# A change to a kernel

A Trainium2 kernel in Tile. Each change is traced through the code before it is run; then its result is given, and at the end why.

## The inputs

From the reference program:

~~~python
D_MODEL = 1024
BATCH = 1
SEQ = 1024
DEPTH = 2
CHUNK = 64
EPS = 1e-6
M_HEADS = 4
M_V = D_MODEL // 8
M_QK = M_V // 2
M_CONV = 4
G_HEADS = 4
G_V = D_MODEL // 16
G_QK = G_V // 2
G_RANK = 16
G_NORMALIZER = 16.0
R_HEADS = 4
R_V = D_MODEL // 16
R_QK = R_V // 2
ROPE_BASE = 10000.0
MAX_OFFSET = 4096
D_FF = 4 * D_MODEL
M_QK_W = M_HEADS * M_QK
M_V_W = M_HEADS * M_V
G_QK_W = G_HEADS * G_QK
G_V_W = G_HEADS * G_V
R_QK_W = R_HEADS * R_QK
R_V_W = R_HEADS * R_V
MIX = M_V_W + G_V_W + R_V_W
IN_SIZES = (M_QK_W, M_QK_W, M_V_W, M_HEADS, M_HEADS, M_V_W,
            G_QK_W, G_QK_W, G_V_W, G_RANK, G_V_W,
            R_QK_W, R_QK_W, R_V_W, R_V_W)
IN_COLS = sum(IN_SIZES)
kernel_name = 'hybrid_mlstm_gla_retention_sandwich'
_drawn_inputs = setup_inputs
def setup_inputs(seed: int = 0) -> dict:
    key = jax.random.key(seed)
    ks = jax.random.split(key, 20)
    f32 = jnp.float32
    def nrm(k, shape, scale):
        return jax.random.normal(k, shape, f32) * scale
    def gain(k, width):
        return 1.0 + nrm(k, (DEPTH, width), 0.02)
    x = nrm(ks[0], (BATCH, SEQ, D_MODEL), 1.0)
    offsets = jax.random.randint(ks[1], (BATCH, 1), 0, MAX_OFFSET, dtype=jnp.int32)
    positions = (offsets + jnp.arange(SEQ, dtype=jnp.int32)[None, :]).astype(jnp.int32)
    return {
        'x': x,
        'positions': positions,
        'norm_pre_mix': gain(ks[2], D_MODEL),
        'norm_post_mix': gain(ks[3], D_MODEL),
        'norm_pre_ffn': gain(ks[4], D_MODEL),
        'norm_post_ffn': gain(ks[5], D_MODEL),
        'w_in': nrm(ks[6], (DEPTH, D_MODEL, IN_COLS), D_MODEL ** -0.5),
        'mlstm_conv_w': nrm(ks[7], (DEPTH, M_CONV, 2 * M_QK_W), M_CONV ** -0.5),
        'mlstm_i_bias': nrm(ks[8], (DEPTH, M_HEADS), 0.1),
        'mlstm_f_bias': jnp.linspace(3.0, 6.0, M_HEADS, dtype=f32)[None, :] + nrm(ks[9], (DEPTH, M_HEADS), 0.1),
        'mlstm_norm': gain(ks[10], M_V_W),
        'gla_w_up': nrm(ks[11], (DEPTH, G_RANK, G_QK_W), G_RANK ** -0.5),
        'gla_gate_bias': nrm(ks[12], (DEPTH, G_QK_W), 0.1),
        'gla_norm': gain(ks[13], G_V_W),
        'ret_norm': gain(ks[14], R_V_W),
        'w_out': nrm(ks[15], (DEPTH, MIX, D_MODEL), MIX ** -0.5),
        'w_ff1': nrm(ks[16], (DEPTH, D_MODEL, D_FF), D_MODEL ** -0.5),
        'w_ff2': nrm(ks[17], (DEPTH, D_FF, D_MODEL), D_FF ** -0.5),
    }
def setup_inputs(seed=0):
    import zlib
    import numpy as np
    out = dict(_drawn_inputs(seed))
    spreads = {}
    factors = {'norm_pre_ffn': 2.846,
     'norm_post_ffn': 2.947,
     'mlstm_i_bias': 64.0,
     'mlstm_norm': 19.214,
     'gla_norm': 25.9,
     'ret_norm': 26.569,
     'norm_post_mix': 2.947}
    for name, (base, spread) in spreads.items():
        noise = np.random.default_rng([zlib.crc32(name.encode()), seed]).standard_normal(out[name].shape)
        drawn = base * np.exp(spread * noise) if base else spread * noise
        out[name] = __import__('jax').numpy.asarray(drawn.astype(out[name].dtype))
    for name, factor in factors.items():
        out[name] = (out[name] * factor).astype(out[name].dtype)
    return out
~~~

## The kernel

This version passes the check below. Parts that the changes do not touch are left out, as marked.

~~~python
import math
from contextlib import ExitStack
import numpy as np
import concourse.bass as bass
import concourse.tile as tile
from concourse import mybir
from concourse._compat import with_exitstack
F32 = mybir.dt.float32
F32R = mybir.dt.float32r
I32 = mybir.dt.int32
U8 = mybir.dt.uint8
AF = mybir.ActivationFunctionType
ALU = mybir.AluOpType
PSUM = bass.MemoryType.PSUM
DRAM = bass.MemoryType.DRAM
P = 128
D = 1024
T = 1024
DEPTH = 2
KT = D // P
NH = 2
TH = T // NH
NC = TH // P
QT = 256
EPS = 1e-6
DFF = 4 * D
LEVELS = (64, 32, 16, 8, 4, 2, 1)
VW = 516
BIG = 1e30
WPRIO = 6000
XPRIO = 8000
EPRIO = 9000
NPRIO = 2500
PROWS = 114
@with_exitstack
def hybrid_trunk(ctx, tc, a, out):
    nc = tc.nc
    V, S, G, PE = nc.vector, nc.scalar, nc.gpsimd, nc.tensor
    cp = ctx.enter_context(tc.tile_pool(name="cp", bufs=1))
    wp = ctx.enter_context(tc.tile_pool(name="wp", bufs=3))
    up = ctx.enter_context(tc.tile_pool(name="up", bufs=16))
    accp = ctx.enter_context(tc.tile_pool(name="accp", bufs=8))
    tp = ctx.enter_context(tc.tile_pool(name="tp", bufs=4))
    np_ = ctx.enter_context(tc.tile_pool(name="np_", bufs=2))
    m1 = ctx.enter_context(tc.tile_pool(name="m1", bufs=1))
    m2 = ctx.enter_context(tc.tile_pool(name="m2", bufs=2))
    dr = ctx.enter_context(tc.tile_pool(name="dr", bufs=1, space=DRAM))
    pd = ctx.enter_context(tc.tile_pool(name="pd", bufs=2, space=PSUM))
    psc = ctx.enter_context(tc.tile_pool(name="psc", bufs=2, space=PSUM))
    pac = ctx.enter_context(tc.tile_pool(name="pac", bufs=3, space=PSUM))
    ptr = ctx.enter_context(tc.tile_pool(name="ptr", bufs=1, space=PSUM))
    dma = nc.sync.dma_start
    def after(later, earlier):
        tc.add_manual_dep(later.ins, earlier.ins.name,
                          mybir.DependencyInfo(mybir.DependencyClass.Sync, mybir.DependencyReason.DATA), reason="order")
    def behind(later, earlier):
        tc.add_manual_dep(later.ins, earlier.ins.name,
                          mybir.DependencyInfo(mybir.DependencyClass.NoSync, mybir.DependencyReason.DATA), reason="order")
    def const(name, shape, dt=F32):
        t = cp.tile(shape, dt, tag=name, name=name)
        dma(out=t, in_=a[name])
        return t
# ... lines 63 to 65 left out
    ones = cp.tile([P, P], F32, tag="ones", name="ones")
    G.memset(ones, 1.0)
    zeros = cp.tile([P, 1], F32, tag="zeros", name="zeros")
    G.memset(zeros, 0.0)
    epsc = cp.tile([P, 1], F32, tag="epsc", name="epsc")
    G.memset(epsc, EPS)
    onec = cp.tile([P, 1], F32, tag="onec", name="onec")
    G.memset(onec, 1.0)
    hD = [dr.tile([KT, P, TH], F32, tag=f"hD{h}", name=f"hD{h}") for h in range(NH)]
    pre_row = m1.tile([16, P], F32, tag="ge", name="pre_row", bufs=2)
    dma(out=pre_row, in_=a["norm_pre_mix"].rearrange("l (k p) -> (l k) p", p=P))
    prm = cp.tile([P, PROWS], F32, tag="prm", name="prm")
    pps = ptr.tile([P, 512], F32, tag="tr", name="pps0")
    PE.transpose(pps[:, 0:16], pre_row, ident[:16, :16])
    V.tensor_copy(out=prm[:, 0:16], in_=pps[:, 0:16])
    def load_params():
        prow = m1.tile([P, P], F32, tag="ge", name="prow", bufs=2)
        G.memset(prow, 0.0)
        for nm, r, n in (("norm_post_mix", 16, 16), ("norm_pre_ffn", 32, 16), ("norm_post_ffn", 48, 16),
                         ("mlstm_norm", 64, 8), ("gla_norm", 72, 4), ("ret_norm", 76, 4)):
            dma(out=prow[r:r + n, :], in_=a[nm].rearrange("l (k p) -> (l k) p", p=P))
        dma(out=prow[80:112, :], in_=a["mlstm_conv_w"].rearrange("l t (k p) -> (l t k) p", p=P))
        dma(out=prow[112:114, :], in_=a["gla_gate_bias"])
        pps = ptr.tile([P, 512], F32, tag="tr", name="pps1")
        PE.transpose(pps[:, 0:P], prow, ident)
        V.tensor_copy(out=prm[:, 16:PROWS], in_=pps[:, 16:PROWS])
    def pcol(l, key, i):
        if key == "mixn":
            c = 64 + 4 * l + i if i < 4 else 72 + 2 * l + i - 4 if i < 6 else 76 + 2 * l + i - 6
        elif key == "conv":
            c = 80 + 16 * l + i
        elif key == "gbias":
            c = 112 + l
        else:
            c = {"pre_mix": 0, "post_mix": 16, "pre_ffn": 32, "post_ffn": 48}[key] + 8 * l + i
        return prm[:, c:c + 1]
    ibs = cp.tile([4, DEPTH], F32, tag="ibs", name="ibs")
    fbs = cp.tile([4, DEPTH], F32, tag="fbs", name="fbs")
    ib = [ibs[:, l:l + 1] for l in range(DEPTH)]
    fb = [fbs[:, l:l + 1] for l in range(DEPTH)]
    def load_small():
        with nc.allow_non_contiguous_dma(reason="16 biases"):
            dma(out=ibs, in_=a["mlstm_i_bias"].rearrange("l h -> h l"))
            dma(out=fbs, in_=a["mlstm_f_bias"].rearrange("l h -> h l"))
    cosD = dr.tile([P, T], F32, tag="cosD", name="cosD")
    sinD = dr.tile([P, T], F32, tag="sinD", name="sinD")
    def rotary(hold):
        TWO_PI = 2.0 * math.pi
# ... lines 114 to 117 left out
        MAGIC = 12582912.0
        PI_LO = float(np.nextafter(np.float32(math.pi), np.float32(0)))
        halfpi = cp.tile([P, 1], F32, tag="halfpi", name="halfpi")
        G.memset(halfpi, math.pi / 2)
        posi = a["positions"]
        for s0 in range(0, T, 512):
            pi = accp.tile([P, 512], I32, tag="acc", name=f"pi{s0}")
            dma(out=pi, in_=posi[0:1, s0:s0 + 512].to_broadcast([P, 512]))
            ang = accp.tile([P, 512], F32, tag="acc", name=f"ang{s0}")
            conv = V.tensor_copy(out=ang, in_=pi)
# ... lines 128 to 130 left out
            kk = accp.tile([P, 512], F32, tag="acc", name=f"kk{s0}")
# ... lines 132 to 136 left out
            sn = accp.tile([P, 512], F32, tag="acc", name=f"sn{s0}")
# ... lines 138 to 141 left out
            cs = accp.tile([P, 512], F32, tag="acc", name=f"cs{s0}")
# ... lines 143 to 146 left out
    cb = cp.tile([P, 768], F32, tag="c_b", name="c_b")
    lmask, dm, gin = cb[:, 0:128], cb[:, 128:640], cb[:, 640:768]
    lvm = cp.tile([P, len(LEVELS) * 64], U8, tag="lvm", name="lvm")
    def load_masks():
        dma(out=cb, in_=a["c_b"])
        lvf = m1.tile([P, len(LEVELS) * 64], F32, tag="mqk", name="lvf")
        dma(out=lvf, in_=a["c_lvm"])
        V.tensor_copy(out=lvm, in_=lvf)
    def zeroed(name, shape):
        t = cp.tile(shape, F32, tag=name, name=name)
        G.memset(t, 0.0)
        return t
# ... lines 159 to 165 left out
    def wslot(src, n, name):
        with tc.high_priority(offset=WPRIO):
            raw = wp.tile([P, 4, 272], F32, tag="raw", name=f"r_{name}")
            dma(out=raw[:, :, :n], in_=src.rearrange("(k p) c -> p k c", p=P))
            hi = wp.tile([P, 4, 272], F32R, tag="whi", name=f"h_{name}")
            lo = wp.tile([P, 4, 272], F32R, tag="wlo", name=f"l_{name}")
            S.copy(out=hi[:, :, :n], in_=raw[:, :, :n])
            V.tensor_tensor(out=lo[:, :, :n], in0=raw[:, :, :n], in1=hi[:, :, :n].bitcast(F32), op=ALU.subtract)
        return hi, lo
    def mm3(ps, ah, al, bh, bl, start, stop):
        PE.matmul(ps, al, bh, start=start, stop=False)
        PE.matmul(ps, ah, bl, start=False, stop=False)
        PE.matmul(ps, ah, bh, start=False, stop=stop)
    def split(src, name):
        hi = up.tile([P, TH], F32R, tag="uh", name=f"uh_{name}")
        lo = up.tile([P, TH], F32R, tag="ul", name=f"ul_{name}")
        S.copy(out=hi, in_=src)
        V.tensor_tensor(out=lo, in0=src, in1=hi.bitcast(F32), op=ALU.subtract)
        return hi, lo
    def fm_group(w, u, evac, name):
        nk = w.shape[0] // 512
        sl = [wslot(w[512 * k:512 * (k + 1), :], 256, f"{name}_{k}") for k in range(nk)]
        ps = [pd.tile([P, 512], F32, tag="d", name=f"d_{name}_{m}") for m in range(2)]
        for k in range(nk):
            for m in range(2):
                for j in range(4):
                    uh, ul = u[4 * k + j]
                    mm3(ps[m], sl[k][0][:, j, m * P:(m + 1) * P], sl[k][1][:, j, m * P:(m + 1) * P],
                        uh, ul, k == 0 and j == 0, k == nk - 1 and j == 3)
                if k == nk - 1:
                    with tc.high_priority(offset=EPRIO):
                        evac(m, ps[m])
    def tm_group(w, u, evac, name):
        n = w.shape[1]
        sl = [wslot(w[512 * k:512 * (k + 1), :], n, f"{name}_{k}") for k in range(2)]
        for c in range(NC):
            ps = pd.tile([P, 512], F32, tag="d", name=f"d_{name}_{c}")
            for kt in range(KT):
                uh, ul = u[kt]
                cs = slice(c * P, (c + 1) * P)
                wh, wl = sl[kt // 4]
                mm3(ps[:, :n], uh[:, cs], ul[:, cs], wh[:, kt % 4, :n], wl[:, kt % 4, :n], kt == 0, kt == KT - 1)
            with tc.high_priority(offset=EPRIO):
                evac(c, ps)
    def sumsq_add(ss, sq, first, eng=V):
        if first:
            return sq
        eng.tensor_tensor(out=ss, in0=ss, in1=sq, op=ALU.add)
        return ss
    def newton(r, v):
        V.tensor_tensor(out=v, in0=v, in1=r, op=ALU.mult)
        V.tensor_tensor(out=v, in0=v, in1=r, op=ALU.mult)
        V.tensor_scalar(out=v, in0=v, scalar1=-0.5, scalar2=1.5, op0=ALU.mult, op1=ALU.add)
        V.tensor_tensor(out=r, in0=r, in1=v, op=ALU.mult)
    def rstd_of(ss, name):
        ps = psc.tile([P, 512], F32, tag="sc", name=f"nps_{name}")
        PE.matmul(ps, ones, ss, start=True, stop=True)
        v = np_.tile([P, TH], F32, tag="nt", name=f"nv_{name}", bufs=3)
        V.tensor_scalar(out=v, in0=ps, scalar1=1.0 / D, scalar2=EPS, op0=ALU.mult, op1=ALU.add)
        r = ss
        S.activation(out=r, in_=v, func=AF.Ln)
        S.activation(out=r, in_=r, func=AF.Exp, scale=-0.5)
        newton(r, v)
        return r
    def square_sum(tiles, name):
        ss = None
        for kt in range(KT):
            if kt == 0:
                ss = np_.tile([P, TH], F32, tag="ss", name=f"ss_{name}", bufs=3)
                S.activation(out=ss, in_=tiles[0], func=AF.Square)
            else:
                sq = np_.tile([P, TH], F32, tag="nt", name=f"sq_{name}_{kt}", bufs=3)
                S.activation(out=sq, in_=tiles[kt], func=AF.Square)
                G.tensor_tensor(out=ss, in0=ss, in1=sq, op=ALU.add)
        return ss
    def pre_norm(h, l, key, name):
        r = rstd_of(square_sum(h, name), name)
        u = []
        for kt in range(KT):
            w = np_.tile([P, TH], F32, tag="nt", name=f"w_{name}_{kt}", bufs=3)
            V.scalar_tensor_tensor(out=w, in0=h[kt], scalar=pcol(l, key, kt), in1=r, op0=ALU.mult, op1=ALU.mult)
            u.append(split(w, f"{name}_{kt}"))
        return u
    def post_norm(half, acc, ss, l, key, name, store):
        r = rstd_of(ss, name)
        for kt in range(KT):
            hl = tp.tile([P, TH], F32, tag="hl", name=f"hl_{name}_{kt}", bufs=2)
            dma(out=hl, in_=hD[half][kt])
            V.tensor_tensor(out=acc[kt], in0=acc[kt], in1=r, op=ALU.mult)
            V.scalar_tensor_tensor(out=acc[kt], in0=acc[kt], scalar=pcol(l, key, kt), in1=hl, op0=ALU.mult, op1=ALU.add)
            if store:
                dma(out=hD[half][kt], in_=acc[kt])
        return acc
    class Proj:
        def __init__(self, l, half):
            n = f"{l}{half}"
            self.l, self.half, self.n = l, half, n
            self.fm = dr.tile([8, P, TH], F32, tag=f"pf{n}", name=f"pf{n}")
            self.v = dr.tile([TH, D], F32, tag=f"pv{n}", name=f"pv{n}")
            self.gate = dr.tile([8, P, TH], F32, tag=f"pg{n}", name=f"pg{n}")
            self.y = dr.tile([8, P, TH], F32, tag=f"py{n}", name=f"py{n}")
            self.gi = dr.tile([2, 2, 4, QT], F32, tag=f"gi{n}", name=f"gi{n}")
            self.gst = m2.tile([P, NC, 80], F32, tag="gst", name=f"gst{n}")
            G.memset(self.gst, 0.0)
    def gate_evac(pj, t0, silu):
        def f(m, ps):
            t = t0 + m
            nm = f"g{pj.n}_{t}"
            x = tp.tile([P, TH], F32, tag="tmp", name=f"gx_{nm}")
            S.copy(out=x, in_=ps)
            z = tp.tile([P, TH], F32, tag="tmp", name=f"gz_{nm}")
            S.activation(out=z, in_=x, func=AF.Abs)
            S.activation(out=z, in_=z, func=AF.Exp, scale=-1.0)
            S.activation(out=z, in_=z, func=AF.Ln, bias=onec)
            V.scalar_tensor_tensor(out=z, in0=x, scalar=0.0, in1=z, op0=ALU.min, op1=ALU.subtract)
            S.activation(out=z, in_=z, func=AF.Exp)
            gc = pcol(pj.l, "mixn", t)
            if silu:
                V.scalar_tensor_tensor(out=z, in0=x, scalar=gc, in1=z, op0=ALU.mult, op1=ALU.mult)
            else:
                V.tensor_scalar(out=z, in0=z, scalar1=gc, scalar2=None, op0=ALU.mult)
            dma(out=pj.gate[t], in_=z)
        return f
    def in_groups(pj, u):
        l = pj.l
        w = a["w_in"][l]
        def fm(c0, t0):
            def ev(m, ps):
                x = tp.tile([P, TH], F32, tag="tmp", name=f"px{pj.n}_{t0 + m}")
                S.copy(out=x, in_=ps)
                dma(out=pj.fm[t0 + m], in_=x)
            return lambda: fm_group(w[:, c0:c0 + 256], u, ev, f"in{pj.n}_{c0}")
        def tm(c0, c1, v0, extra=()):
            def ev(c, ps):
                x = tp.tile([P, 256], F32, tag="tmp", name=f"pv{pj.n}_{c0}_{c}")
                S.copy(out=x, in_=ps[:, :256])
                dma(out=pj.v[c * P:(c + 1) * P, v0:v0 + 256], in_=x)
                for d0, s0, n in extra:
                    V.tensor_copy(out=pj.gst[:, c, d0:d0 + n], in_=ps[:, s0:s0 + n])
            return lambda: tm_group(w[:, c0:c1], u, ev, f"in{pj.n}_{c0}")
        def gate(c0, t0, silu):
            return lambda: fm_group(w[:, c0:c0 + 256], u, gate_evac(pj, t0, silu), f"in{pj.n}_{c0}")
        main = [tm(768, 1032, 256, ((0, 256, 4), (32, 260, 4))),
                tm(1800, 2072, 512, ((64, 256, 16),)),
                fm(0, 0), fm(256, 2),
                tm(512, 768, 0),
                fm(1544, 4), fm(2328, 6),
                tm(2584, 2840, 768)]
        gates = [gate(1032, 0, False), gate(1288, 2, False), gate(2072, 4, True), gate(2840, 6, True)]
        return main, gates
    mcar = [None]
    def neg_softplus(x, e, name):
        S.activation(out=e, in_=x, func=AF.Abs)
        S.activation(out=e, in_=e, func=AF.Exp, scale=-1.0)
        S.activation(out=e, in_=e, func=AF.Ln, bias=onec[:x.shape[0]])
        V.scalar_tensor_tensor(out=x, in0=x, scalar=0.0, in1=e, op0=ALU.min, op1=ALU.subtract)
    def mixer(pj, prev, q):
        l, half = pj.l, pj.half
        nm = f"{pj.n}{q}"
        t0 = q * QT
        first = half == 0 and q == 0
        c0 = 2 * q
        if first:
            G.memset(Cst, 0.0)
            G.memset(Sg, 0.0)
            G.memset(Sr, 0.0)
        ps = ptr.tile([P, 512], F32, tag="tr", name=f"rt{nm}")
        for c in range(2):
            PE.transpose(ps[:80, c * P:(c + 1) * P], pj.gst[:, c0 + c, :], ident)
        st = m1.tile([36, QT], F32, tag="st", name=f"st{nm}")
        G.memset(st, 0.0)
        it = st[0:4, :]
        V.tensor_scalar(out=it, in0=ps[0:4, :QT], scalar1=ib[l], scalar2=None, op0=ALU.add)
        lf = m1.tile([4, QT], F32, tag="lf", name=f"lf{nm}")
        V.tensor_scalar(out=lf, in0=ps[32:36, :QT], scalar1=fb[l], scalar2=None, op0=ALU.add)
        gw = m1.tile([16, QT + P], F32, tag="ga", name=f"ga{nm}")
        dma(out=gw[:, QT:], in_=a["gla_w_up"][l])
        V.tensor_copy(out=gw[:, :QT], in_=ps[64:80, :QT])
        b = m1.tile([4, QT], F32, tag="b", name=f"b{nm}")
        neg_softplus(lf, b, nm)
        for c in range(2):
            cs = slice(c * P, (c + 1) * P)
            V.tensor_tensor_scan(out=b[:, cs], data0=lf[:, cs], data1=zeros[:4, :].to_broadcast([4, P]), initial=0.0, op0=ALU.add, op1=ALU.add)
        m = m2.tile([4, QT + 1], F32, tag="m", name=f"m{nm}")
        if first:
            G.memset(m[:, 0:1], 0.0)
        else:
            V.tensor_copy(out=m[:, 0:1], in_=mcar[0][:, QT:QT + 1])
        V.tensor_tensor_scan(out=m[:, 1:], data0=lf, data1=it, initial=m[:, 0:1], op0=ALU.add, op1=ALU.max)
        mcar[0] = m
        gi = m1.tile([4, 2, QT], F32, tag="gi", name=f"gi{nm}")
        V.tensor_tensor(out=gi[:, 0, :], in0=m[:, 1:], in1=b, op=ALU.subtract)
        gv = gi.rearrange("h g (c t) -> h g c t", c=2)
        V.tensor_tensor(out=gv[:, 1], in0=m[:, 0:QT].rearrange("h (c t) -> h c t", c=2)[:, :, 0:1].to_broadcast([4, 2, P]),
                        in1=gv[:, 0], op=ALU.subtract)
        S.activation(out=gi[:, 1, :], in_=gi[:, 1, :], func=AF.Exp)
        dma(out=pj.gi[q].rearrange("g h t -> h g t"), in_=gi)
        V.tensor_tensor(out=it, in0=it, in1=b, op=ALU.subtract)
        S.activation(out=st[32:36, :], in_=m[:, 1:], func=AF.Exp, scale=-1.0)
        ps = ptr.tile([P, 512], F32, tag="tr", name=f"st{nm}")
        for c in range(2):
            PE.transpose(ps[:, c * 36:(c + 1) * 36], st[:, c * P:(c + 1) * P], ident[:36, :36])
        gT = m1.tile([P, 2, 36], F32, tag="gT", name=f"gT{nm}")
        V.tensor_copy(out=gT, in_=ps[:, :72].rearrange("p (c k) -> p c k", c=2))
        cv = m1.tile([P, 4, QT + 4], F32, tag="cv", name=f"cv{nm}")
        src = pj.fm.rearrange("k p t -> p k t")
        if q == 0:
            if prev is None:
                G.memset(cv[:, :, 0:3], 0.0)
            else:
                dma(out=cv[:, :, 0:3], in_=prev.fm.rearrange("k p t -> p k t")[:, 0:4, TH - 3:TH])
            dma(out=cv[:, :, 3:QT + 3], in_=src[:, 0:4, 0:QT])
        else:
            dma(out=cv[:, :, 0:QT + 3], in_=src[:, 0:4, t0 - 3:t0 + QT])
        mqk = m1.tile([P, 4, QT], F32, tag="mqk", name=f"mqk{nm}")
        for k in range(4):
            for t in range(4):
                wc = pcol(l, "conv", 4 * t + k)
                if t == 0:
                    V.tensor_scalar(out=mqk[:, k, :], in0=cv[:, k, 0:QT], scalar1=wc, scalar2=None, op0=ALU.mult)
                else:
                    V.scalar_tensor_tensor(out=mqk[:, k, :], in0=cv[:, k, t:t + QT], scalar=wc, in1=mqk[:, k, :],
                                           op0=ALU.mult, op1=ALU.add)
        z = cv[:, :, 0:QT]
        S.activation(out=z, in_=mqk, func=AF.Abs)
        S.activation(out=z, in_=z, func=AF.Exp, scale=-1.0)
        S.activation(out=z, in_=z, func=AF.Ln, bias=onec)
        V.scalar_tensor_tensor(out=z, in0=mqk, scalar=0.0, in1=z, op0=ALU.min, op1=ALU.subtract)
        S.activation(out=z, in_=z, func=AF.Exp)
        V.tensor_tensor(out=mqk[:, 0:2, :], in0=mqk[:, 0:2, :], in1=z[:, 0:2, :], op=ALU.mult)
        V.scalar_tensor_tensor(out=mqk[:, 2:4, :], in0=mqk[:, 2:4, :], scalar=64 ** -0.5, in1=z[:, 2:4, :], op0=ALU.mult, op1=ALU.mult)
        gqk = m1.tile([P, 2, QT], F32, tag="gqk", name=f"gqk{nm}")
        dma(out=gqk, in_=src[:, 4:6, t0:t0 + QT])
        gq, gk = gqk[:, 0, :], gqk[:, 1, :]
        V.tensor_scalar(out=gq, in0=gq, scalar1=float(np.float32(32 ** -0.5)), scalar2=None, op0=ALU.mult)
        ps = psc.tile([P, 512], F32, tag="sc", name=f"la{nm}")
        PE.matmul(ps[:, :QT], gw[:, QT:], gw[:, :QT], start=True, stop=True)
        la = m1.tile([P, QT], F32, tag="qe", name=f"la{nm}")
        S.activation(out=la, in_=ps[:, :QT], func=AF.Identity, bias=pcol(l, "gbias", 0))
        ge = m1.tile([P, QT], F32, tag="ge", name=f"ge{nm}", bufs=2)
        neg_softplus(la, ge, nm)
        B = m1.tile([P, QT], F32, tag="B", name=f"B{nm}")
        for c in range(2):
            cs = slice(c * P, (c + 1) * P)
            V.tensor_tensor_scan(out=B[:, cs], data0=la[:, cs], data1=zeros.to_broadcast([P, P]), initial=0.0, op0=ALU.add, op1=ALU.add)
        qk = m1.tile([P, QT], F32, tag="ge", name=f"qk{nm}", bufs=2)
        V.tensor_tensor(out=qk, in0=gq, in1=gk, op=ALU.mult)
        ps = psc.tile([P, 512], F32, tag="sc", name=f"dd{nm}")
        for c in range(2):
            PE.matmul(ps[:, 4 * c:4 * c + 4], qk[:, c * P:(c + 1) * P], hsel, start=True, stop=True)
        dd = m1.tile([P, 8], F32, tag="dd", name=f"dd{nm}")
        V.tensor_copy(out=dd, in_=ps[:, :8])
        Pg = m1.tile([P, 2, 4, P], F32, tag="Pg", name=f"Pg{nm}")
        Pg8 = Pg.rearrange("p c h t -> p (c h) t")
        G.tensor_tensor(out=Pg8, in0=ident.unsqueeze(1).to_broadcast([P, 8, P]), in1=dd.unsqueeze(2).to_broadcast([P, 8, P]), op=ALU.mult)
        def level_operands(li, s):
            nb = QT // (2 * s)
            Bv = B.rearrange("p (n w s) -> p n w s", w=2, s=s)
            ref = Bv[:, :, 0, s - 1:s].to_broadcast([P, nb, s])
            e = m1.tile([P, QT], F32, tag="ge", name=f"e{nm}_{s}", bufs=2)
            ev = e.rearrange("p (n w s) -> p n w s", w=2, s=s)
            V.tensor_tensor(out=ev[:, :, 0, :], in0=ref, in1=Bv[:, :, 0, :], op=ALU.subtract)
            V.tensor_tensor(out=ev[:, :, 1, :], in0=Bv[:, :, 1, :], in1=ref, op=ALU.subtract)
            S.activation(out=e, in_=e, func=AF.Exp, scale=1.0 / 16.0)
            qb, kb = Qg[li % 2], Kg[li % 2]
            gqv = gq.rearrange("p (n w s) -> p n w s", w=2, s=s)
            gkv = gk.rearrange("p (n w s) -> p n w s", w=2, s=s)
            for h in range(4):
                hs = slice(32 * h, 32 * h + 32)
                V.tensor_tensor(out=qb[hs, h, :].rearrange("p (n s) -> p n s", s=s), in0=gqv[hs, :, 1, :], in1=ev[hs, :, 1, :], op=ALU.mult)
            return V.tensor_tensor(out=kb.rearrange("p (n w s) -> p n w s", w=2, s=s)[:, :, 0, :], in0=gkv[:, :, 0, :], in1=ev[:, :, 0, :], op=ALU.mult)
        ready = level_operands(0, LEVELS[0])
        for li, s in enumerate(LEVELS):
            qb, kb = Qg[li % 2], Kg[li % 2]
            if li + 1 < len(LEVELS):
                ready = level_operands(li + 1, LEVELS[li + 1])
            ps = psc.tile([P, 512], F32, tag="sc", name=f"gs{nm}_{s}")
            for c in range(2):
                mm = PE.matmul(ps[:, c * 256:(c + 1) * 256], kb[:, c * P:(c + 1) * P], qb[:, :, c * 64:(c + 1) * 64], start=True, stop=True)
                if c == 0 and li + 1 < len(LEVELS):
                    behind(mm, ready)
            n2 = 64 // s
            V.copy_predicated(out=Pg.rearrange("p c h (n w s) -> p (c h) n w s", w=2, s=s)[:, :, :, 1, :],
                              mask=lvm[:, li * 64:(li + 1) * 64].rearrange("p (n s) -> p n s", s=s).unsqueeze(1).to_broadcast([P, 8, n2, s]),
                              data=ps.rearrange("p (k n s) -> p k n s", k=8, s=s))
        E1 = m1.tile([P, QT], F32, tag="E1", name=f"E1{nm}")
        S.activation(out=E1, in_=B, func=AF.Exp, scale=1.0 / 16.0)
        kd = m1.tile([P, QT], F32, tag="kd", name=f"kd{nm}")
        Bc = B.rearrange("p (c t) -> p c t", c=2)
        V.tensor_tensor(out=kd.rearrange("p (c t) -> p c t", c=2), in0=Bc[:, :, P - 1:P].to_broadcast([P, 2, P]), in1=Bc, op=ALU.subtract)
        S.activation(out=kd, in_=kd, func=AF.Exp, scale=1.0 / 16.0)
        V.tensor_tensor(out=kd, in0=kd, in1=gk, op=ALU.mult)
        qe = m1.tile([P, QT], F32, tag="qe", name=f"qe{nm}")
        V.tensor_tensor(out=qe, in0=gq, in1=E1, op=ALU.mult)
        rqk = m1.tile([P, 2, QT], F32, tag="rqk", name=f"rqk{nm}")
        dma(out=rqk, in_=src[:, 6:8, t0:t0 + QT])
        ct = m1.tile([P, 2, QT], F32, tag="k2", name=f"ct{nm}", bufs=3)
        g0 = half * TH + t0
        dma(out=ct[:, 0, :], in_=cosD[:, g0:g0 + QT])
        dma(out=ct[:, 1, :], in_=sinD[:, g0:g0 + QT])
        rot = m1.tile([P, 2, QT], F32, tag="k2", name=f"rot{nm}", bufs=3)
        V.stream_shuffle(out=rot, in_=rqk, mask=[(i + 16) % 32 for i in range(32)])
        V.tensor_tensor(out=rqk, in0=rqk, in1=ct[:, 0:1, :].to_broadcast([P, 2, QT]), op=ALU.mult)
        V.tensor_tensor(out=rot, in0=rot, in1=ct[:, 1:2, :].to_broadcast([P, 2, QT]), op=ALU.mult)
        V.tensor_tensor(out=rqk, in0=rqk, in1=rot, op=ALU.add)
        for c in range(2):
            cn = f"{nm}{c}"
            cs = slice(c * P, (c + 1) * P)
            tok = t0 + c * P
            vt = m2.tile([P, 1028], F32, tag="vt", name=f"vt{cn}")
            vm = vt[:, 0:VW].rearrange("p (h e) -> p h e", h=4)
            G.memset(vm[:, :, 128:129], 1.0)
            dma(out=vm[:, :, 0:128], in_=pj.v[tok:tok + P, 0:512].rearrange("t (h e) -> t h e", h=4))
            dma(out=vt[:, VW:], in_=pj.v[tok:tok + P, 512:1024])
            Gb = m1.tile([P, 4, P], F32, tag="k2", name=f"Gb{cn}", bufs=3)
            dma(out=Gb, in_=pj.gi[q, 0][:, cs].unsqueeze(0).to_broadcast([P, 4, P]))
            isb = m1.tile([P, 2, P], F32, tag="isb", name=f"isb{cn}")
            for hh in range(2):
                dma(out=isb[64 * hh:64 * hh + 64], in_=pj.gi[q, 1].rearrange("(r x) t -> x r t", x=2)[hh, :, cs].unsqueeze(0).to_broadcast([64, 2, P]))
            for hh in range(2):
                hs = slice(64 * hh, 64 * hh + 64)
                S.copy(out=Qm.rearrange("p (r x) t -> p r x t", x=2)[hs, :, hh, :], in_=mqk[hs, 0:2, cs])
            psm = psc.tile([P, 512], F32, tag="sc", name=f"ms{cn}")
            for r in range(2):
                PE.matmul(psm[:, r * 256:(r + 1) * 256], mqk[:, 2 + r, cs], Qm[:, 2 * r:2 * r + 2, :], start=True, stop=True)
            E = m1.tile([P, 4, P], F32, tag="E", name=f"E{cn}", bufs=3)
            wk = m2.tile([P, 4], F32, tag="wk", name=f"wk{cn}")
            for h in range(4):
                V.scalar_tensor_tensor(out=E[:, h, :], in0=Gb[:, h, :], scalar=gT[:, c, h:h + 1], in1=lmask, op0=ALU.subtract, op1=ALU.max)
            S.activation(out=E, in_=E, func=AF.Exp, scale=-1.0)
            V.tensor_copy(out=wk, in_=E[:, :, P - 1:P].rearrange("p h o -> p (h o)"))
            Pm = E
            V.tensor_tensor(out=Pm, in0=psm.rearrange("p (h t) -> p h t", h=4), in1=E, op=ALU.mult)
            qi = m1.tile([P, 2, P], F32, tag="qi", name=f"qi{cn}")
            V.tensor_tensor(out=qi, in0=mqk[:, 0:2, cs], in1=isb, op=ALU.mult)
            num = []
            for r in range(2):
                pn = pac.tile([P, 512], F32, tag="ac", name=f"mn{cn}_{r}")
                PE.matmul(pn[:, 0:258], qi[:, r, :], Cst[:, r, :], start=True, stop=False)
                for x in range(2):
                    h = 2 * r + x
                    PE.matmul(pn[:, x * 129:(x + 1) * 129], Pm[:, h, :], vm[:, h, :], start=False, stop=x == 1)
                num.append(pn)
            ps = ptr.tile([P, 512], F32, tag="tr", name=f"mk{cn}")
            for r in range(2):
                PE.transpose(ps[:, r * P:(r + 1) * P], mqk[:, 2 + r, cs], ident)
            kw = m1.tile([P, 4, 64], F32, tag="kt_", name=f"kw{cn}")
            V.tensor_tensor(out=kw, in0=ps[:, 0:256].rearrange("p (h d) -> p h d", h=4), in1=wk.unsqueeze(2).to_broadcast([P, 4, 64]), op=ALU.mult)
            for r in range(2):
                ps = ptr.tile([P, 512], F32, tag="tr", name=f"mu{cn}_{r}")
                PE.matmul(ps[:, 0:258], kw[:, 2 * r:2 * r + 2, :], vt[:, r * 258:(r + 1) * 258], start=True, stop=True)
                for x in range(2):
                    hs = slice(64 * x, 64 * x + 64)
                    es = slice(129 * x, 129 * x + 129)
                    V.scalar_tensor_tensor(out=Cst[hs, r, es], in0=Cst[hs, r, es], scalar=isb[hs, r, P - 1:P], in1=ps[hs, es], op0=ALU.mult, op1=ALU.add)
            for h in range(4):
                hs = slice(32 * h, 32 * h + 32)
                S.copy(out=Qr[hs, h, :], in_=rqk[hs, 0, cs])
            psr = psc.tile([P, 512], F32, tag="sc", name=f"rs{cn}")
            PE.matmul(psr, rqk[:, 1, cs], Qr, start=True, stop=True)
            Pr = m1.tile([P, 4, P], F32, tag="E", name=f"Pr{cn}", bufs=3)
            V.tensor_tensor(out=Pr, in0=psr.rearrange("p (h t) -> p h t", h=4), in1=dm.rearrange("p (h t) -> p h t", h=4), op=ALU.mult)
            qg = m1.tile([P, P], F32, tag="qg", name=f"qg{cn}")
            V.tensor_tensor(out=qg, in0=rqk[:, 0, cs], in1=gin, op=ALU.mult)
            gr = pac.tile([P, 512], F32, tag="ac", name=f"gr{cn}")
            PE.matmul(gr[:, 0:256], qe[:, cs], Sg, start=True, stop=False)
            for h in range(4):
                PE.matmul(gr[:, 64 * h:64 * h + 64], Pg[:, c, h, :], vt[:, VW + 64 * h:VW + 64 * h + 64], start=False, stop=False)
            PE.matmul(gr[:, 256:512], qg, Sr, start=False, stop=False)
            for h in range(4):
                PE.matmul(gr[:, 256 + 64 * h:256 + 64 * h + 64], Pr[:, h, :], vt[:, VW + 256 + 64 * h:VW + 256 + 64 * h + 64], start=False, stop=h == 3)
            ps = ptr.tile([P, 512], F32, tag="tr", name=f"gk{cn}")
            PE.transpose(ps[:, 0:P], kd[:, cs], ident)
            PE.transpose(ps[:, P:2 * P], rqk[:, 1, cs], ident)
            kt_ = m1.tile([P, 2, P], F32, tag="kt_", name=f"kt{cn}")
            V.tensor_copy(out=kt_[:, 0, :], in_=ps[:, 0:P])
            V.tensor_tensor(out=kt_[:, 1, :].rearrange("p (h d) -> p h d", h=4), in0=ps[:, P:2 * P].rearrange("p (h d) -> p h d", h=4),
                            in1=gout[:, 0:4].unsqueeze(2).to_broadcast([P, 4, 32]), op=ALU.mult)
            ps = ptr.tile([P, 512], F32, tag="tr", name=f"gu{cn}")
            PE.matmul(ps[:, 0:256], kt_[:, 0, :], vt[:, VW:VW + 256], start=True, stop=True)
            PE.matmul(ps[:, 256:512], kt_[:, 1, :], vt[:, VW + 256:VW + 512], start=True, stop=True)
            for h in range(4):
                hs = slice(32 * h, 32 * h + 32)
                es = slice(64 * h, 64 * h + 64)
                V.scalar_tensor_tensor(out=Sg[hs, es], in0=Sg[hs, es], scalar=E1[hs, c * P + P - 1:c * P + P], in1=ps[hs, es], op0=ALU.mult, op1=ALU.add)
                V.scalar_tensor_tensor(out=Sr[hs, es], in0=Sr[hs, es], scalar=gout[hs, 4:5],
                                       in1=ps[hs, 256 + 64 * h:256 + 64 * h + 64], op0=ALU.mult, op1=ALU.add)
            sst = m2.tile([P, 12], F32, tag="sst", name=f"sst{cn}")
            y = [m2.tile([P, 4, P], F32, tag="yt", name=f"y{cn}{g}") for g in range(2)]
            rd = m2.tile([P, 8], F32, tag="rd", name=f"rd{cn}")
            for r in range(2):
                for x in range(2):
                    h = 2 * r + x
                    S.activation(out=y[0][:, h, :], in_=num[r][:, 129 * x:129 * x + 128], func=AF.Square, accum_out=sst[:, h:h + 1])
                den = num[r][:, 128:258:129]
                rr = rd[:, 2 * r:2 * r + 2]
                V.scalar_tensor_tensor(out=rr, in0=den, scalar=-1.0, in1=gT[:, c, 32 + 2 * r:34 + 2 * r], op0=ALU.mult, op1=ALU.max)
                V.tensor_tensor(out=rr, in0=den, in1=rr, op=ALU.max)
            V.reciprocal(out=rd[:, 4:8], in_=rd[:, 0:4])
            for h in range(8):
                S.activation(out=y[1][:, h // 2, 64 * (h % 2):64 * (h % 2) + 64], in_=gr[:, 64 * h:64 * h + 64], func=AF.Square, accum_out=sst[:, 4 + h:5 + h])
            V.scalar_tensor_tensor(out=sst[:, 0:4], in0=sst[:, 0:4], scalar=0.5, in1=rd[:, 4:8], op0=ALU.mult, op1=ALU.mult)
            V.tensor_tensor(out=sst[:, 0:4], in0=sst[:, 0:4], in1=rd[:, 4:8], op=ALU.mult)
            V.tensor_scalar(out=sst, in0=sst, scalar1=1.0 / 64.0, scalar2=EPS, op0=ALU.mult, op1=ALU.add)
            sc = m2.tile([P, 12], F32, tag="scl", name=f"scl{cn}")
            S.activation(out=sc, in_=sst, func=AF.Ln)
            S.activation(out=sc, in_=sc, func=AF.Exp, scale=-0.5)
            V.tensor_tensor(out=sst, in0=sst, in1=sc, op=ALU.mult)
            V.tensor_tensor(out=sst, in0=sst, in1=sc, op=ALU.mult)
            V.tensor_scalar(out=sst, in0=sst, scalar1=-0.5, scalar2=1.5, op0=ALU.mult, op1=ALU.add)
            V.tensor_tensor(out=sc, in0=sc, in1=sst, op=ALU.mult)
            V.tensor_tensor(out=sc[:, 0:4], in0=sc[:, 0:4], in1=rd[:, 4:8], op=ALU.mult)
            for r in range(2):
                V.tensor_tensor(out=y[0][:, 2 * r:2 * r + 2, :], in0=num[r][:, 0:258].rearrange("p (x e) -> p x e", x=2)[:, :, 0:128],
                                in1=sc[:, 2 * r:2 * r + 2].unsqueeze(2).to_broadcast([P, 2, P]), op=ALU.mult)
            V.tensor_tensor(out=y[1].rearrange("p k (x e) -> p (k x) e", x=2), in0=gr.rearrange("p (h e) -> p h e", h=8),
                            in1=sc[:, 4:12].unsqueeze(2).to_broadcast([P, 8, 64]), op=ALU.mult)
            for g in range(2):
                gt = m1.tile([P, 4, P], F32, tag="k2", name=f"gt{cn}{g}", bufs=3)
                dma(out=gt, in_=pj.gate.rearrange("k p t -> p k t")[:, 4 * g:4 * g + 4, tok:tok + P])
                ps = ptr.tile([P, 512], F32, tag="tr", name=f"yp{cn}{g}")
                for j in range(4):
                    PE.transpose(ps[:, j * P:(j + 1) * P], y[g][:, j, :], ident)
                V.tensor_tensor(out=gt, in0=ps.rearrange("p (k t) -> p k t", k=4), in1=gt, op=ALU.mult)
                dma(out=pj.y.rearrange("k p t -> p k t")[:, 4 * g:4 * g + 4, tok:tok + P], in_=gt)
    def mixer_tiles(n):
        ts_ = []
        for tag in ("mqk", "cv", "Pg"):
            t = m1.tile([P, 2, TH], F32, tag=tag, name=f"o{n}_{tag}")
            ts_ += [t[:, 0, :], t[:, 1, :]]
        for tag in ("gqk", "rqk"):
            t = m1.tile([P, TH], F32, tag=tag, name=f"o{n}_{tag}")
            ts_.append(t)
        return ts_
    def load_y(pj):
        n = pj.n
        y = []
        for kt in range(KT):
            hi = up.tile([P, TH], F32R, tag="uh", name=f"uh_y{n}_{kt}")
            lo = up.tile([P, TH], F32R, tag="ul", name=f"ul_y{n}_{kt}")
            dma(out=lo.bitcast(F32), in_=pj.y[kt])
            S.copy(out=hi, in_=lo.bitcast(F32))
            V.tensor_tensor(out=lo, in0=lo.bitcast(F32), in1=hi.bitcast(F32), op=ALU.subtract)
            y.append((hi, lo))
        return y
    def out_proj(pj, y, tiles=None):
        l, n = pj.l, pj.n
        acc = []
        ss = np_.tile([P, TH], F32, tag="ss", name=f"sso{n}", bufs=3)
        for g in range(4):
            def ev(m, ps):
                kt = 2 * g + m
                t = tiles[kt] if tiles else accp.tile([P, TH], F32, tag="acc", name=f"o{n}_{kt}")
                V.tensor_copy(out=t, in_=ps)
                acc.append(t)
                block_sq(ss, t, ps, kt)
            fm_group(a["w_out"][l][:, 256 * g:256 * (g + 1)], y, ev, f"out{n}_{g}")
        return acc, ss
    def block_sq(ss, src, ps, kt):
        if kt == 0:
            S.activation(out=ss, in_=src, func=AF.Square)
        else:
            S.activation(out=ps, in_=src, func=AF.Square)
            V.tensor_tensor(out=ss, in0=ss, in1=ps, op=ALU.add)
    def ffn_steps(l, half, u, late=False, done=None):
# ... lines 631 to 633 left out
        NCH = DFF // 512
        def f1(c, g):
            def ev(m, ps):
                f = 2 * g + m
                nm = f"hid{n}_{c}_{f}"
                r = tp.tile([P, TH], F32, tag="tmp", name=f"r_{nm}")
                S.activation(out=r, in_=ps, func=AF.Relu)
                hi = up.tile([P, TH], F32R, tag="uh", name=f"h_{nm}")
                lo = up.tile([P, TH], F32R, tag="ul", name=f"l_{nm}")
                S.activation(out=hi, in_=r, func=AF.Square)
                G.tensor_tensor(out=r, in0=r, in1=r, op=ALU.mult)
                V.tensor_tensor(out=lo, in0=r, in1=hi.bitcast(F32), op=ALU.subtract)
                hid[(c, f)] = (hi, lo)
            col = 512 * c + 256 * g
            fm_group(a["w_ff1"][l][:, col:col + 256], u, ev, f"f1{n}_{c}_{g}")
        def f2(c, g):
            def ev(m, ps):
                kt = 2 * g + m
                if c == 0:
                    t = accp.tile([P, TH], F32, tag="acc", name=f"f{n}_{kt}")
# ... lines 654 to 658 left out
                if c == NCH - 1:
                    if kt == 0:
                        st["ss"] = np_.tile([P, TH], F32, tag="ss", name=f"ssf{n}", bufs=3)
# ... lines 662 to 666 left out
        for c in range(NCH):
            if c + 1 < NCH:
                steps.append(lambda c=c: f1(c + 1, 0))
            if late and c + 2 == NCH:
                steps.append(lambda c=c: f1(c + 1, 1))
            for g in range(4):
                steps.append(lambda c=c, g=g: f2(c, g))
            if c + 1 < NCH and not (late and c + 2 == NCH):
                steps.append(lambda c=c: f1(c + 1, 1))
        return steps, st
    def run(steps):
        for s in steps:
            s()
    x_last = []
    def x_norm(h):
        u = [(up.tile([P, TH], F32R, tag="uh", name=f"uh_x{h}_{kt}"), up.tile([P, TH], F32R, tag="ul", name=f"ul_x{h}_{kt}"))
             for kt in range(KT)]
        for c in range(NC):
            n = f"{h}_{c}"
            cs = slice(c * P, (c + 1) * P)
            xt = m1.tile([P, D], F32, tag="Pg" if c % 2 else "cv", name=f"xin{n}")
            r0 = h * TH + c * P
            with tc.high_priority(offset=XPRIO):
                dma(out=xt, in_=a["x"][0, r0:r0 + P, :])
            pool, tag = (pac, "ac") if c % 2 else (psc, "sc")
            ps = [pool.tile([P, 512], F32, tag=tag, name=f"xps{n}_{g}") for g in range(2)]
            st = m2.tile([P, 12], F32, tag="sst", name=f"xst{n}")
# ... lines 694 to 702 left out
            for g in range(2):
                w = np_.tile([P, 4, P], F32, tag="nt", name=f"xw{n}_{g}", bufs=3)
# ... lines 705 to 717 left out
    def x_residual(h):
        for c in range(NC):
            n = f"{h}_{c}"
            xt = m1.tile([P, D], F32, tag="Pg" if c % 2 else "cv", name=f"xr{n}")
            r0 = h * TH + c * P
            dma(out=xt, in_=a["x"][0, r0:r0 + P, :])
            for g in range(2):
                ps = psc.tile([P, 512], F32, tag="sc", name=f"xrp{n}_{g}")
# ... lines 726 to 728 left out
                w = np_.tile([P, 4, P], F32, tag="nt", name=f"xrw{n}_{g}", bufs=3)
# ... lines 730 to 734 left out
    def mix_norms(l, half, acc, ss):
        with tc.high_priority(offset=NPRIO):
            h = post_norm(half, acc, ss, l, "post_mix", f"pm{l}{half}", True)
            return pre_norm(h, l, "pre_ffn", f"uf{l}{half}"), h
    def ffn_norms(l, half, st):
        with tc.high_priority(offset=NPRIO):
            h = post_norm(half, st["acc"], st["ss"], l, "post_ffn", f"pf{l}{half}", l + 1 < DEPTH)
            if l + 1 < DEPTH:
                return pre_norm(h, l + 1, "pre_mix", f"u{l + 1}{half}")
        final(half, h)
        return None
    def final(half, h):
        for c in range(NC):
            ot = m1.tile([P, D], F32, tag="Pg" if c % 2 else "cv", name=f"ot{half}_{c}")
            for g in range(2):
                ps = psc.tile([P, 512], F32, tag="sc", name=f"ops{half}_{c}_{g}")
# ... lines 751 to 758 left out
    def residual_tokens(h):
        ht = []
        for c in range(NC):
            if c < 2:
                t = m2.tile([P, D], F32, tag="vt", name=f"ht{c}")
                ht.append([t[:, 0:512], t[:, 512:D]])
            else:
                ht.append([m1.tile([P, 512], F32, tag=("k2", "E")[c - 2], name=f"ht{c}_{g}", bufs=3) for g in range(2)])
            for g in range(2):
                ps = psc.tile([P, 512], F32, tag="sc", name=f"hps{c}_{g}")
# ... lines 769 to 772 left out
    def last_norm(l, ht):
        bank = [[None] * NC, [None] * NC]
        src = [[None] * NC, [None] * NC]
        def done(kt, t):
            g, j = divmod(kt, 4)
            S.mul(out=t, in_=t, mul=pcol(l, "post_ffn", kt))
            for c in range(NC):
                if j == 0:
                    pool, tag = ((pac, "ac"), (pac, "ac"), (pac, "ac"), (ptr, "tr"))[c] if g == 0 else \
                        ((psc, "sc"), (psc, "sc"), (pac, "ac"), (pac, "ac"))[c]
                    bank[g][c] = pool.tile([P, 512], F32, tag=tag, name=f"fin{g}_{c}")
                PE.transpose(bank[g][c][:, j * P:(j + 1) * P], t[:, c * P:(c + 1) * P], ident)
                if j == 3:
                    if g == 0:
                        src[g][c] = tp.tile([P, 512], F32, tag="tmp", name=f"fins{c}")
# ... lines 788 to 790 left out
        def finish(half, ss):
            ps = ptr.tile([P, 512], F32, tag="tr", name="fss")
            for c in range(NC):
                PE.matmul(ps[:, c:c + 1], ss[:, c * P:(c + 1) * P], ones[:, 0:1], start=True, stop=True)
            v = m2.tile([P, NC], F32, tag="sst", name="fv")
            r = m2.tile([P, NC], F32, tag="scl", name="fr")
# ... lines 797 to 824 left out
    uf0, _ = mix_norms(0, 0, *o)
# ... lines 826 to 833 left out
    uf1, _ = mix_norms(0, 1, *o)
# ... lines 835 to 844 left out
    uf0, _ = mix_norms(1, 0, *o)
# ... lines 846 to 848 left out
    for q in range(2):
        mixer(pj[1, 1], pj[1, 0], q)
    steps, st = ffn_steps(1, 0, uf0, late=True)
    run(steps[:-7])
    o = out_proj(pj[1, 1], load_y(pj[1, 1]), mixer_tiles("11"))
# ... lines 854 to 860 left out
def _constants():
# ... lines 862 to 866 left out
    lg = np.log1p(-np.exp2(-5.0 - np.arange(4))).astype(np.float32).astype(np.float64)
    sc = 32.0 ** -0.5
    dm = np.where(j <= i, 1.0, 0.0)[:, None, :] * np.exp(np.maximum(i - j, 0)[:, None, :] * lg[None, :, None]) * sc
    gin = np.exp((i + 1) * lg[p // 32][:, None])
    gout = np.exp((P - 1 - p)[:, None] * lg[None, :]) * sc
    gout = np.concatenate([gout, np.exp(P * lg[p // 32])[:, None]], 1)
    hsel = p[:, None] // 32 == np.arange(4)[None, :]
    c = {"c_a": np.concatenate([np.eye(P), freq, hsel, gout], 1).astype(np.float32),
         "c_b": np.concatenate([lmask, dm.reshape(P, 4 * P), gin], 1).astype(np.float32)}
    m = np.zeros((P, len(LEVELS), 64), np.float32)
    for li, s in enumerate(LEVELS):
        x = np.arange(64)
        blk = x // s
        m[:, li, :] = (p[:, None] // s == 2 * blk[None, :])
    c["c_lvm"] = m.reshape(P, -1)
    return c
_INS = ["x", "positions", "norm_pre_mix", "norm_post_mix", "norm_pre_ffn", "norm_post_ffn", "w_in",
        "mlstm_conv_w", "mlstm_i_bias", "mlstm_f_bias", "mlstm_norm", "gla_w_up", "gla_gate_bias",
        "gla_norm", "ret_norm", "w_out", "w_ff1", "w_ff2"]
def _build(arrays):
    import concourse.bacc as _bacc
    nc = _bacc.Bacc("TRN2", target_bir_lowering=False, num_devices=1, dynamic_dma_scratch_size=1024)
    aps = {}
    for name, arr in arrays.items():
        aps[name] = nc.dram_tensor(f"in_{name}_dram", arr.shape, mybir.dt.from_np(arr.dtype), kind="ExternalInput").ap()
    out = nc.dram_tensor("out_0_dram", (1, T, D), F32, kind="ExternalOutput").ap()
    with tile.TileContext(nc) as tc:
        hybrid_trunk(tc, aps, out)
    return nc
def kernel(**inputs):
    from concourse.bass_utils import run_bass_kernel_spmd as _run
    arrays = {n: np.ascontiguousarray(inputs[n]) for n in _INS}
    arrays.update(_constants())
    nc = _build(arrays)
    r = _run(nc, [{f"in_{n}_dram": v for n, v in arrays.items()}], core_ids=[0])
    return r.results[0]["out_0_dram"]
~~~

## The check

Each version is built for the chip and then run in the instruction-level simulator with its race detector on. The run must end, and the outputs must be finite and agree with the reference within bounds. A version can fail by a data race, a semaphore race, a deadlock, NaN or inf, wrong values, a read of memory that it has not written, or a refusal by the build. The simulator fills memory that was never written with NaN and refuses most reads of bytes that still belong to an earlier tile. Tile gives a tile its slot at its first write; tiles of one tag take their slots in the order in which the code first writes them, while other ready work may be reordered; a deadlock over slots is found when the kernel is built.

## Change 1, to the kernel above

~~~diff
--- before.py
+++ after.py
@@ -439,15 +439,18 @@
             qb, kb = Qg[li % 2], Kg[li % 2]
             if li + 1 < len(LEVELS):
                 ready = level_operands(li + 1, LEVELS[li + 1])
-            ps = psc.tile([P, 512], F32, tag="sc", name=f"gs{nm}_{s}")
-            for c in range(2):
-                mm = PE.matmul(ps[:, c * 256:(c + 1) * 256], kb[:, c * P:(c + 1) * P], qb[:, :, c * 64:(c + 1) * 64], start=True, stop=True)
-                if c == 0 and li + 1 < len(LEVELS):
-                    behind(mm, ready)
             n2 = 64 // s
-            V.copy_predicated(out=Pg.rearrange("p c h (n w s) -> p (c h) n w s", w=2, s=s)[:, :, :, 1, :],
-                              mask=lvm[:, li * 64:(li + 1) * 64].rearrange("p (n s) -> p n s", s=s).unsqueeze(1).to_broadcast([P, 8, n2, s]),
-                              data=ps.rearrange("p (k n s) -> p k n s", k=8, s=s))
+            for g in range(2):
+                ps = psc.tile([P, 512], F32, tag="sc", name=f"gs{nm}_{s}_{g}")
+                hs = slice(64 * g, 64 * g + 64)
+                for c in range(2):
+                    mm = PE.matmul(ps[:, c * 128:(c + 1) * 128], kb[hs, c * P:(c + 1) * P], qb[hs, 2 * g:2 * g + 2, c * 64:(c + 1) * 64], start=True, stop=True)
+                    if c == 0 and g == 0 and li + 1 < len(LEVELS):
+                        behind(mm, ready)
+                for c in range(2):
+                    V.copy_predicated(out=Pg[:, c, 2 * g:2 * g + 2, :].rearrange("p h (n w s) -> p h n w s", w=2, s=s)[:, :, :, 1, :],
+                              mask=lvm[:, li * 64:(li + 1) * 64].rearrange("p (n s) -> p n s", s=s).unsqueeze(1).to_broadcast([P, 2, n2, s]),
+                              data=ps[:, 128 * c:128 * c + 128].rearrange("p (k n s) -> p k n s", k=2, s=s))
         E1 = m1.tile([P, QT], F32, tag="E1", name=f"E1{nm}")
         S.activation(out=E1, in_=B, func=AF.Exp, scale=1.0 / 16.0)
         kd = m1.tile([P, QT], F32, tag="kd", name=f"kd{nm}")
~~~

### Trace

1. The diff has one hunk, inside the GLA level loop of `mixer`.
- Removed: one `ps` tile per level (pool `psc`, tag "sc", bufs=2), two K=128 matmuls of 256 columns each, one `copy_predicated` over `Pg` with 8 (c h) rows.
- Added: a loop `g` in 0..1 with its own `ps` (tag "sc", [P, 512] fp32, one bank); `hs = slice(64*g, 64*g+64)`; two matmuls with K=64, lhsT `kb[hs, c*P:(c+1)*P]`, rhs `qb[hs, 2g:2g+2, c*64:(c+1)*64]`, output `ps[:, c*128:(c+1)*128]`.
- `behind(mm, ready)` now only for c == 0, g == 0.
- Added: two `copy_predicated` per g into `Pg[:, c, 2g:2g+2, :]`, mask broadcast [P, 2, n2, s], data `ps[:, 128c:128c+128]`.

2. Does the K=64 product equal the K=128 product? The allocation of `Qg` and `Kg` is in lines left out. The printed writer is `qb[hs, h, :]` with `hs = slice(32*h, 32*h+32)`: head h has data on partitions 32h..32h+31, 128 columns (nb*s = QT/2 = 128). The original sums over all 128 partitions per head, which gives per-head scores only when the other partitions of each head's column block are zero; since that version is correct, they are zero.
- g=0: partitions 0..63, heads 0 (0..31) and 1 (32..63). Both data blocks are inside `hs`.
- g=1: partitions 64..127, heads 2 (64..95) and 3 (96..127). Both inside.
The dropped rows multiplied zeros of `qb`. The sums keep every nonzero term. The new reads are a subset of bytes the old matmuls read, so no unwritten byte of `kb` or `qb` comes in.

3. Shapes of the matmul. lhsT is [64, 128], rhs is [64, 2, 64] = 128 moving columns, output [128, 128]. M=128, N=128 ≤ 512. Both operands start at partition 64g, that is 0 or 64. The Trainium skill, TensorE: Matmul & The Clock Gate, states that the tile row must match where lhsT and rhs start in SBUF, at 0/32/64/96, and the tile column must match the output's start partition. Here both operands start at the same partition and the output starts at 0. A 3-D moving operand `qb[:, :, c*64:(c+1)*64]` was already in use; of its free dims only the count on the middle dim falls from 4 to 2. The operands are legal.

4. Two row tiles and PSUM banks. Can g=0 (rows 0..63) and g=1 (rows 64..127) write one bank at once? The Trainium skill, PSUM — Partial Sum Buffer, warns that two TensorE writes from different row tiles into one bank and quadrant collide. The line `ps = psc.tile([P, 512], F32, tag="sc", name=f"gs{nm}_{s}_{g}")` sits inside the g loop, so each row tile has its own tile. Slot walk with two slots A and B, level s=64: g=0 takes A, g=1 takes B, or A again only after release. Release of A depends on all its accessors, including both `copy_predicated` reads, which wait on the matmuls' completion. Level s=32: g=0 takes a slot whose previous tile has been read out; the same at s=8 and at s=1. Within one tile the two matmuls (c=0, c=1) share `hs`, hence one row tile. After the last level the next "sc" tile, `psm`, likewise needs a release first. Every reuse of a bank passes through a VectorE read that follows the matmuls.

5. Written bits. Both matmuls in a bank carry `start=True, stop=True`. c=0 writes columns 0..127; c=1 clears the bank's bits and writes 128..255. The same page states that the first-matmul flag clears bits, not data, so columns 0..127 keep their values; nothing accumulates afterwards. The reads cover `128*c : 128*c+128` for c=0,1, i.e. 0..255, exactly what was written. Columns 256..511 are never read, so stale bytes of the earlier tile stay untouched.

6. Index mapping of the copy. Old layout: column c*256 + h*64 + x maps to `Pg[:, c, h]`, with x = n*s + j landing at t = n*2s + s + j. New layout: column c*128 + k*64 + x of tile g maps to head 2g+k.
- s=64, n2=1: out view [P, 2, 1, 64], t = 64..127; data k=2, n = 128/(2·64) = 1; mask [P, 2, 1, 64].
- s=8, n2=8: out [P, 2, 8, 8]; data n = 128/16 = 8; mask `lvm[:, 192:256]` as [P, 8, 8], broadcast to 2.
- s=1, n2=64: out [P, 2, 64, 1]; data n = 64; mask `lvm[:, 384:448]`.
Check g=1, c=1, k=1: rhs column 64+x is `qb[64:128, 3, 64+x]`, output column 128+64+x, destination `Pg[:, 1, 3, ...]`. Head 3, chunk 1, as before. The four (g, c) pairs cover all eight (c, h) rows once. Each operand has three free dims, with data in PSUM and mask in SBUF starting at partition 0 like the output; one PSUM tensor input only. `Pg` is fully written before by `G.tensor_tensor(out=Pg8, ...)`, which keeps the unmasked elements defined.

7. VectorE reading the bank while TensorE writes it. The c=0 copy reads 0..127 of the bank in which the c=1 matmul writes 128..255. In the code both matmuls come before both copies, and Tile serializes same-bank pairs of two engines within one tile, so the c=0 copy waits for the c=1 matmul too. The pair is ordered.

8. Ping-pong buffers. `level_operands(li+1)` writes `Qg[(li+1)%2]`, `Kg[(li+1)%2]`, last read by the four matmuls of level li−1, all traced earlier. Tile records the write-after-read for g=1 matmuls as it does for g=0. For li=0 the target is buffer 1, read last in the previous mixer call; for li=6 no operands are prepared. These edges come from access history, not from `behind`.

9. Deadlock. `behind` is a NoSync edge from one matmul to `ready`, an instruction traced earlier; edges point backward only. Restricting it to g == 0 drops no data ordering. Slot chain: tile (li, g=0) needs a slot freed by copies of level li−1, which need level li−1 matmuls, which need `ready` of level li, which needs level li−2 matmuls and a "ge" slot freed by earlier operand work. None of these need a level li tile. The earlier "sc" tiles `la` and `dd` are read before the loop. First writes of the tag follow code order: g=0 then g=1. Each tile is written and read out before the next one's first write in program order, so two slots suffice with other users of "sc".

10. Space. Pool `psc` keeps tag "sc" at one bank per slot; banks total 2+2+3+1 = 8, unchanged. No SBUF tile is added.

11. Weighing. No fault was found in values, written bytes, bank use, slots or operand rules. The riskiest new access is the pair of row-tile matmuls at partitions 0 and 64, closed by the per-g `psc.tile(...)` line that gives each its own bank. A small residual risk lies in the build's handling of the partition-64 operands. The forecast is that the version passes.

Verdict before the run: it passes the check (chance of passing: 88 in 100).

### Result

The version passed the check.

## Why change 1 passed

A near version failed with a data race:

~~~text
PsumBankConflict: PSUM bank conflict (core 0): PE WRITE(gs000_64_1994) and the earlier PE WRITE(gs000_64_1994) both use PSUM bank 2, partitions 0-31, and nothing orders them: the earlier instruction is PE instruction #1015 and engine PE is only synchronized with PE instructions through #979. PSUM collision: two Tensor Engine matmuls from different row tiles (stationary operands at SBUF partitions 0 and 32, tiling mode 32x128) write the same PSUM bank quadrant (partitions 0-127 and 0-127) without ordering. The PE array runs different row tiles of one tiling mode concurrently; on trn2 this is NRT error 1004 (PSUM_COLLISION) at 4 or more fp32 columns per matmul and silently wrong sums at 1-2 co [cut]
~~~

From that version to this one:

~~~diff
--- before.py
+++ after.py
@@ -440,15 +440,16 @@
             if li + 1 < len(LEVELS):
                 ready = level_operands(li + 1, LEVELS[li + 1])
-            ps = psc.tile([P, 512], F32, tag="sc", name=f"gs{nm}_{s}")
-            for c in range(2):
-                for h in range(4):
-                    hs = slice(32 * h, 32 * h + 32)
-                    mm = PE.matmul(ps[:, c * 256 + 64 * h:c * 256 + 64 * h + 64], kb[hs, c * P:(c + 1) * P], qb[hs, h, c * 64:(c + 1) * 64], start=True, stop=True)
-                    if c == 0 and h == 0 and li + 1 < len(LEVELS):
+            n2 = 64 // s
+            for g in range(2):
+                ps = psc.tile([P, 512], F32, tag="sc", name=f"gs{nm}_{s}_{g}")
+                hs = slice(64 * g, 64 * g + 64)
+                for c in range(2):
+                    mm = PE.matmul(ps[:, c * 128:(c + 1) * 128], kb[hs, c * P:(c + 1) * P], qb[hs, 2 * g:2 * g + 2, c * 64:(c + 1) * 64], start=True, stop=True)
+                    if c == 0 and g == 0 and li + 1 < len(LEVELS):
                         behind(mm, ready)
-            n2 = 64 // s
-            V.copy_predicated(out=Pg.rearrange("p c h (n w s) -> p (c h) n w s", w=2, s=s)[:, :, :, 1, :],
-                              mask=lvm[:, li * 64:(li + 1) * 64].rearrange("p (n s) -> p n s", s=s).unsqueeze(1).to_broadcast([P, 8, n2, s]),
-                              data=ps.rearrange("p (k n s) -> p k n s", k=8, s=s))
+                for c in range(2):
+                    V.copy_predicated(out=Pg[:, c, 2 * g:2 * g + 2, :].rearrange("p h (n w s) -> p h n w s", w=2, s=s)[:, :, :, 1, :],
+                              mask=lvm[:, li * 64:(li + 1) * 64].rearrange("p (n s) -> p n s", s=s).unsqueeze(1).to_broadcast([P, 2, n2, s]),
+                              data=ps[:, 128 * c:128 * c + 128].rearrange("p (k n s) -> p k n s", k=2, s=s))
         E1 = m1.tile([P, QT], F32, tag="E1", name=f"E1{nm}")
         S.activation(out=E1, in_=B, func=AF.Exp, scale=1.0 / 16.0)
~~~

The weakest point was the new TensorE row tiling. `kb[hs, c * P:(c + 1) * P]` starts at partition 0 for g=0 and at 64 for g=1. The Trainium skill, PSUM — Partial Sum Buffer, states that different row tiles may not write one bank at the same time and that software must keep them apart. The line that keeps it right is `ps = psc.tile([P, 512], F32, tag="sc", name=f"gs{nm}_{s}_{g}")` inside the g loop. Each row tile gets its own tile, and the two matmuls within a tile share `hs`. A slot is reused only after both `copy_predicated` reads of it.

The near version had one `ps` per level, written by matmuls at `hs = slice(32 * h, 32 * h + 32)`. Its message names `gs000_64_1994` on both sides in bank 2, with stationary operands at partitions 0 and 32, likely h=0 and h=1 of c=0 at s=64. The columns were disjoint and the writes still collided; message and skill page agree. The original kernel also wrote one `ps` per level, with two matmuls, but both contracted over 128 partitions from partition 0, so there was a single row tile.

Values hold because heads 2g and 2g+1 lie inside `hs`. The chip was not run.

The trace in hindsight. Step 4 decided it: the tile allocated inside the g loop keeps the row tiles at partitions 0 and 64 in separate PSUM tiles, which lie in different banks or are separated by the release of a slot; the near version lacked this. One sentence of step 4 is too wide: not every reuse of an "sc" bank passes through a VectorE read, since the tile that feeds `la` is read by `S.activation`; the ordering holds all the same, because that ScalarE read also waits on the matmul. Step 2 rested on left-out lines: the allocation of `Qg` and `Kg` is not printed, and the zeros outside each head's 32 partitions were inferred from the original kernel passing; the agreement with the reference in the simulator supports that inference. The doubt in step 11 about operands starting at partition 64 is settled for the build and the simulator; the chip was not run.

To carry over. When a matmul's contraction is split into partition slices, so that the stationary operands start at different partitions, check that row tiles of one tiling mode each write their own PSUM tile, or that their writes to one bank quadrant are ordered by a wait or an explicit drain; disjoint columns of one bank do not separate them.
